# A change to a kernel

A Trainium2 kernel in raw Bass. Each change is traced through the code before it is run; then its result is given, and at the end why.

## The inputs

From the reference program:

~~~python
D_MODEL = 1024
BATCH = 1
SEQ = 512
DEPTH = 1
LRU_WIDTH = 512
LRU_BLOCKS = 8
LRU_BLOCK_DIM = LRU_WIDTH // LRU_BLOCKS
LRU_CONV = 4
LRU_C = 8.0
N_HEADS = 8
HEAD_DIM = 64
ATT_WIDTH = N_HEADS * HEAD_DIM
MIX_WIDTH = LRU_WIDTH + ATT_WIDTH
IN_WIDTH = 2 * LRU_WIDTH + 3 * ATT_WIDTH
MOBA_BLOCK = 256
MOBA_TOPK = 3
Q_CHUNK = 32
D_FF = 3072
FFN_CONV = 3
PLE_DIM = 256
EPS = 1e-6
NEG = -1e30
kernel_name = "hymba_rglru_moba_convffn_ple"
_drawn_inputs = setup_inputs
def setup_inputs(seed: int = 0) -> dict:
    key = jax.random.key(seed)
    ks = jax.random.split(key, 24)
    f32 = jnp.float32
    def nrm(k, shape, scale):
        return jax.random.normal(k, shape, f32) * scale
    def gain(k, shape):
        return 1.0 + 0.05 * jax.random.normal(k, shape, f32)
    u = jax.random.uniform(ks[9], (DEPTH, LRU_WIDTH), f32, 0.9, 0.999)
    a0 = u ** (1.0 / LRU_C)
    lru_lambda = jnp.log(a0) - jnp.log1p(-a0)
    return {
        "x": nrm(ks[0], (BATCH, SEQ, D_MODEL), 1.0),
        "p": nrm(ks[1], (DEPTH, BATCH, SEQ, PLE_DIM), 1.0),
        "ln_mix": gain(ks[2], (DEPTH, D_MODEL)),
        "w_in": nrm(ks[3], (DEPTH, D_MODEL, IN_WIDTH), D_MODEL ** -0.5),
        "conv_w": nrm(ks[4], (DEPTH, LRU_CONV, LRU_WIDTH), LRU_CONV ** -0.5),
        "conv_b": nrm(ks[5], (DEPTH, LRU_WIDTH), 0.01),
        "gate_a_w": nrm(ks[6], (DEPTH, LRU_BLOCKS, LRU_BLOCK_DIM, LRU_BLOCK_DIM), LRU_BLOCK_DIM ** -0.5),
        "gate_a_b": nrm(ks[7], (DEPTH, LRU_WIDTH), 0.01),
        "gate_x_w": nrm(ks[8], (DEPTH, LRU_BLOCKS, LRU_BLOCK_DIM, LRU_BLOCK_DIM), LRU_BLOCK_DIM ** -0.5),
        "gate_x_b": nrm(ks[10], (DEPTH, LRU_WIDTH), 0.01),
        "lru_lambda": lru_lambda,
        "q_gain": gain(ks[11], (DEPTH, HEAD_DIM)),
        "k_gain": gain(ks[12], (DEPTH, HEAD_DIM)),
        "w_out": nrm(ks[13], (DEPTH, MIX_WIDTH, D_MODEL), MIX_WIDTH ** -0.5),
        "ln_ffn": gain(ks[14], (DEPTH, D_MODEL)),
        "w_up": nrm(ks[15], (DEPTH, D_MODEL, 2 * D_FF), D_MODEL ** -0.5),
        "ffn_conv_w": nrm(ks[16], (DEPTH, FFN_CONV, D_FF), FFN_CONV ** -0.5),
        "ffn_conv_b": nrm(ks[17], (DEPTH, D_FF), 0.01),
        "w_down": nrm(ks[18], (DEPTH, D_FF, D_MODEL), D_FF ** -0.5),
        "ln_ple": gain(ks[19], (DEPTH, D_MODEL)),
        "w_ple_gate": nrm(ks[20], (DEPTH, D_MODEL, D_MODEL), D_MODEL ** -0.5),
        "w_ple_proj": nrm(ks[21], (DEPTH, PLE_DIM, D_MODEL), PLE_DIM ** -0.5),
    }
def setup_inputs(seed=0):
    import zlib
    import numpy as np
    out = dict(_drawn_inputs(seed))
    spreads = {}
    factors = {'gate_a_b': 64.0,
     'gate_x_b': 60.922,
     'q_gain': 6.474,
     'k_gain': 7.162,
     'ffn_conv_b': 8.0,
     'ln_ple': 7.356,
     'conv_b': 2.798}
    for name, (base, spread) in spreads.items():
        noise = np.random.default_rng([zlib.crc32(name.encode()), seed]).standard_normal(out[name].shape)
        drawn = base * np.exp(spread * noise) if base else spread * noise
        out[name] = __import__('jax').numpy.asarray(drawn.astype(out[name].dtype))
    for name, factor in factors.items():
        out[name] = (out[name] * factor).astype(out[name].dtype)
    return out
~~~

## The kernel

This version passes the check below. Parts that the changes do not touch are left out, as marked.

~~~python
from contextlib import ExitStack
import concourse.bass as bass
from concourse import mybir
F32 = mybir.dt.float32
F32R = mybir.dt.float32r
I32 = mybir.dt.int32
ALU = mybir.AluOpType
ACT = mybir.ActivationFunctionType
AX = mybir.AxisListType
P = 128
T = 512
TT = T // P
# ... lines 13 to 15 left out
LT = LRU // P
# ... lines 17 to 20 left out
FT = FF // P
# ... lines 22 to 26 left out
KB = 1024
# ... lines 28 to 34 left out
C_UP = C_OA + 4
PHASES = 3
PH_CHUNKS = 2 * FT // PHASES + KD
PH_PAIRS = FT // PHASES // 2
C_PP = C_UP + PHASES * PH_CHUNKS
# ... lines 40 to 42 left out
V_LN_MIX, V_CONV_W, V_CONV_B, V_BA, V_BX, V_LAM = 0, 8, 24, 28, 32, 40
V_LN_FFN, V_LN_PLE, V_QG, V_KG, NA = 44, 52, 60, 61, 62
V_FCW, V_FCB, NB = NA, NA + 3 * FT, 4 * FT
# ... lines 46 to 73 left out
HALF = T // 2
# ... lines 75 to 79 left out
def down_index(c):
    ph, i = divmod(c - C_UP, PH_CHUNKS)
    return ph * KD + i - 16 if 0 <= ph < PHASES and i >= 16 else None
def whole_count(c):
    if c < C_UP:
        return c - (RING - 1)
    return c - (RING - 1) - KD * min((c - C_UP) // PH_CHUNKS, PHASES)
def slope(h):
    return 2.0 ** (-8.0 * (h + 1) / HEADS)
def build(nc, x, x_t, p_t, lead_in, weights, vectors, gates, out):
    with ExitStack() as ctx:
# ... lines 91 to 94 left out
        def sem(name):
            return ctx.enter_context(nc.semaphore(name))
# ... lines 97 to 102 left out
        BIG = 96 * KB
# ... lines 104 to 125 left out
        ahi = at("ahi", [P, PH_PAIRS, 7, HALF], BIG, F32R)
        alo = at("alo", [P, PH_PAIRS, 7, HALF], BIG + 28 * KB, F32R)
# ... lines 128 to 137 left out
        ts = at("ts", [P, 5, HALF], 207 * KB)
# ... lines 139 to 187 left out
        wg_ok = sem("wg_ok")
        ident_ok, dist_ok, pool_step = sem("ident_ok"), sem("dist_ok"), sem("pool_step")
        sp_step, sp_ok = sem("sp_step"), sem("sp_ok")
        exp_lam, exp_ok_lru, row_sq = sem("exp_lam"), sem("exp_ok_lru"), sem("row_sq")
        u_hi, u_lo = sem("u_hi"), sem("u_lo")
        ss_step, ms_ok, std_ok, rstd_ok = sem("ss_step"), sem("ms_ok"), sem("std_ok"), sem("rstd_ok")
        ones_ok, rstd_split, acc_split = sem("ones_ok"), sem("rstd_split"), sem("acc_split")
        diag_ok, bc_done, rbc_ok = sem("diag_ok"), sem("bc_done"), sem("rbc_ok")
        lx_ok = sem("lx_ok")
        xs_ok, tap_ok, conv_step, gs_ok, gelu_ok = (sem(n) for n in ("xs_ok", "tap_ok", "conv_step", "gs_ok", "gelu_ok"))
        gw_hi, gw_lo, xc_hi, xc_lo = sem("gw_hi"), sem("gw_lo"), sem("xc_hi"), sem("xc_lo")
        gates_done, r_ok, i_ok, tanh_ok, sqrt_ok = (sem(n) for n in ("gates_done", "r_ok", "i_ok", "tanh_ok", "sqrt_ok"))
        den_ok, lru_step, y_ok, y_hi, y_lo = (sem(n) for n in ("den_ok", "lru_step", "y_ok", "y_hi", "y_lo"))
        sq_ok, red_ok, qk_step, qk_ms, qk_std, qk_norm_ok = (
            sem(n) for n in ("sq_ok", "red_ok", "qk_step", "qk_ms", "qk_std", "qk_norm_ok"))
        qk_t, qkT_hi, qkT_lo = sem("qk_t"), sem("qkT_hi"), sem("qkT_lo")
        q_out, q_low, q_up = sem("q_out"), sem("q_low"), sem("q_up")
        k_out = [sem(f"k_out{p}") for p in range(1, PAIRS)]
        k_two = [sem(f"k_two{p}") for p in range(1, PAIRS)]
        low_ok = sem("low_ok")
        v_rows, s_mid, v_hi, v_lo, qg_ok = sem("v_rows"), sem("s_mid"), sem("v_hi"), sem("v_lo"), sem("qg_ok")
        s_done, logit_ok, exp_ok, rinv_ok, prob_ok, top_ok = (
            sem(n) for n in ("s_done", "logit_ok", "exp_ok", "rinv_ok", "prob_ok", "top_ok"))
        pt_done, prT_hi, prT_lo, pv_done = (sem(n) for n in ("pt_done", "prT_hi", "prT_lo", "pv_done"))
        pv_moved, att_ok, att_hi, att_lo = (sem(n) for n in ("pv_moved", "att_ok", "att_hi", "att_lo"))
        half_done = sem("half_done")
        part_ok = sem("part_ok")
        res_add = sem("res_add")
# ... lines 216 to 221 stand in the diff
        last_done, left_out = sem("last_done"), sem("left_out")
        gate_ok, sig_ok, mul_ok, fin_ok, out_done = (sem(n) for n in ("gate_ok", "sig_ok", "mul_ok", "fin_ok", "out_done"))
        block = ctx.enter_context(nc.Block())
        @block.sync
        def _(sp):
            def load(c, s):
                if isinstance(c, int) and c < 2 * RING:
                    sp.wait_ge(half_lo, 2 * (c - RING) + 3)
                elif isinstance(c, int) and down_index(c - RING) is not None:
                    sp.wait_ge(d_lo, 2 * (down_index(c - RING) + 1))
                    sp.wait_ge(w_sum, 2 * (down_index(c - RING) + 1))
                elif isinstance(c, int):
                    sp.wait_ge(w_lo, whole_count(c - RING))
                else:
                    sp.wait_ge(w_lo, c - (2 * RING - 1))
                sp.dma_start(raw[s][:, :], weights[bass.ds(c * P, P), :]).then_inc(raw_in[s], 16)
            def load_slab(k):
                sp.dma_start(res[:, k, :], x_t[:, k, :]).then_inc(slab_in[k], 16)
            def load_x(j):
                sp.dma_start(xtok[:, j, :], x[j * P:(j + 1) * P, :]).then_inc(x_in[j], 16)
            def load_half(k):
                half_cols = slice((k % 2) * LRU, (k % 2 + 1) * LRU)
                sp.dma_start(raw[k // 2][:, half_cols], weights[(k // 2) * P:(k // 2 + 1) * P, half_cols]).then_inc(half_in[k], 16)
            load_slab(0)
            sp.dma_start(raw[0][:, 2 * P:LRU], weights[0:P, 2 * P:LRU]).then_inc(half_in[KD], 16)
            load_slab(1)
            load_half(1)
            load_slab(2)
            load_half(2)
            sp.dma_start(vec[:, :], vectors[:, :]).then_inc(vec_in, 16)
# ... lines 252 to 266 left out
            sp.dma_start(gw[:, :, :], gates[:, :, :]).then_inc(gw_in, 16)
            for m in range(1, LT):
                load(C_GL + m, m)
            with sp.Fori(2, C_OL // RING) as i:
# ... lines 271 to 275 left out
            sp.wait_ge(qkT_lo, PAIRS)
            for p in range(1, PAIRS):
                sp.dma_start(q_spare[p][upper, :].bitcast(F32), qT[0][lower, p, :].bitcast(F32)).then_inc(q_out, 16)
            sp.wait_ge(q_out, 16 * (PAIRS - 1))
            for p in range(1, PAIRS):
                sp.dma_start(qT[0][lower, p, :].bitcast(F32), qT[1][upper, p, :].bitcast(F32)).then_inc(q_low, 16)
            load(C_OL + 3, (C_OL + 3) % RING)
            sp.wait_ge(q_low, 16 * (PAIRS - 1))
            for p in range(1, PAIRS):
                sp.dma_start(qT[1][upper, p, :].bitcast(F32), q_spare[p][upper, :].bitcast(F32)).then_inc(q_up, 16)
            load(C_OA, C_OA % RING)
            sp.wait_ge(q_up, 16 * (PAIRS - 1))
            def key_out(p):
                sp.wait_ge(qkT_lo, PAIRS + p + 1)
                for half in (upper, lower):
                    sp.dma_start(k_more[p][half, :, :].bitcast(F32), kT[p][lower, :, :].bitcast(F32)).then_inc(k_out[p - 1], 16)
            def key_twice(p):
                sp.wait_ge(k_out[p - 1], 32)
                sp.dma_start(kT[p][lower, :, :].bitcast(F32), kT[p][upper, :, :].bitcast(F32)).then_inc(k_two[p - 1], 16)
            key_out(1)
            key_out(2)
            key_twice(1)
            load(C_OA + 1, (C_OA + 1) % RING)
            key_out(3)
            key_twice(2)
            load(C_OA + 2, (C_OA + 2) % RING)
            key_twice(3)
            load(C_OA + 3, (C_OA + 3) % RING)
# ... lines 304 to 310 stand in the diff
                sp.dma_start(out[:, m, :], fin[:, m, :]).then_inc(out_done, 16)
            sp.wait_ge(fin_ok, KD)
            sp.dma_start(out[:, KD - 1, T // 2:T], fin[:, KD - 1, T // 2:T]).then_inc(out_done, 16)
            sp.wait_ge(out_done, 16 * (KD + 1))
        @block.gpsimd
        def _(pool):
            nc.gpsimd.memset(ones[:, :], 1.0).then_inc(ident_ok, 1)
            nc.gpsimd.memset(ident[:, :], 0.0).then_inc(pool_step, 1)
            pool.wait_ge(pool_step, 1)
            nc.gpsimd.affine_select(out=ident[:, :], in_=ident[:, :], compare_op=ALU.not_equal, fill=1.0, base=0,
                                    pattern=[[-1, P]], channel_multiplier=1).then_inc(ident_ok, 1)
            nc.gpsimd.iota(iota[:, :], pattern=[[1, T]], base=-(T - P), channel_multiplier=-1).then_inc(pool_step, 1)
            pool.wait_ge(pool_step, 2)
            nc.gpsimd.tensor_copy(dist[:, :], iota[:, :]).then_inc(pool_step, 1)
            pool.wait_ge(pool_step, 3)
            nc.gpsimd.affine_select(out=dist[:, :], in_=dist[:, :], compare_op=ALU.is_ge, fill=NEG, base=T - P,
                                    pattern=[[-1, T]], channel_multiplier=1).then_inc(dist_ok, 1)
            def lo_part(c, s):
                pool.wait_ge(w_hi, whole_count(c) if isinstance(c, int) else c - (RING - 1))
                nc.gpsimd.tensor_tensor(wlo[s][:, 0:CW // 2], raw[s][:, 0:CW // 2], whi[s][:, 0:CW // 2].bitcast(F32), ALU.subtract)
                nc.gpsimd.tensor_tensor(wlo[s][:, CW // 2:CW], raw[s][:, CW // 2:CW], whi[s][:, CW // 2:CW].bitcast(F32),
                                        ALU.subtract).then_inc(w_lo, 1)
            for n in range(KD + 1):
                k = max(n - 1, 0)
                w = slice(n * 2 * P if n else P, (n + 1) * 2 * P) if n < 2 else slice((k % 2) * LRU, (k % 2 + 1) * LRU)
                pool.wait_ge(half_hi, n + 1)
                nc.gpsimd.tensor_tensor(wlo[k // 2][:, w], raw[k // 2][:, w] if n else lead[:, KD + P:KD + 2 * P],
                                        whi[k // 2][:, w].bitcast(F32), ALU.subtract).then_inc(half_lo, 1)
# ... lines 339 to 353 left out
                nc.gpsimd.tensor_copy(whi[s][:, :], raw[s][:, :]).then_inc(w_hi, 1)
                lo_part(c, s)
            pool.wait_ge(prob_ok, 4)
            both_parts(C_OA, 0)
            pool.wait_ge(prob_ok, 6)
            both_parts(C_OA + 1, 1)
            att_split(0)
            pool.wait_ge(prob_ok, 10)
            both_parts(C_OA + 2, 2)
            att_split(1)
            pool.wait_ge(prob_ok, 14)
            both_parts(C_OA + 3, 3)
            att_split(2)
            def first_sum(n):
                c = down_chunk(n)
                s, quarter = c % RING, raw[c % RING][:, :].rearrange("p (b w) -> p b w", w=HALF)
                pool.wait_ge(raw_in[s], 16 * (c // RING))
                if n >= RING:
                    pool.wait_ge(x_low[n % RING], 16 * (n // RING))
                nc.gpsimd.tensor_tensor(ws[n % RING][:, 4, :], quarter[:, 2, :], quarter[:, 3, :], ALU.add).then_inc(s1_ok, 1)
            def down_low(n):
                s = down_chunk(n) % RING
                pool.wait_ge(d_hi, 4 * n + 1)
                nc.gpsimd.tensor_tensor(wlo[s][:, 0:CW // 2], raw[s][:, CW // 2:CW], whi[s][:, 0:CW // 2].bitcast(F32),
                                        ALU.subtract).then_inc(d_lo, 1)
                pool.wait_ge(d_hi, 4 * n + 2)
                nc.gpsimd.tensor_tensor(wlo[s][:, CW // 2:CW], ws[n % RING][:, 0:2, :].rearrange("p b w -> p (b w)"),
# ... lines 381 to 388 stand in the diff
                    lo_part(c, c % RING)
# ... lines 390 to 395 stand in the diff
            left = slice(0, T // 2)
            pool.wait_ge(mul_ok, KD)
            nc.gpsimd.tensor_tensor(fin[:, KD - 1, left], sg[:, KD - 1, left], res[:, KD - 1, left], ALU.add).then_inc(left_out, 1)
        @block.scalar
        def _(act):
            act.dma_start(lead[:, :], lead_in[:, :]).then_inc(half_in[0], 16)
            def hi_part(c, s, use_done=True):
                act.wait_ge(raw_in[s], (c - s) * (16 // RING) if not isinstance(c, int) else 16 * (c // RING))
                if use_done:
                    act.wait_ge(chunk_done, c - (RING - 1))
                nc.scalar.activation(whi[s][:, :], raw[s][:, :], ACT.Copy).then_inc(w_hi, 1)
            def square_x(j):
                act.wait_ge(x_in[j], 16)
                if j:
                    act.wait_ge(row_sq, j - 1)
                nc.scalar.activation(junk[0][:, :], xtok[:, j, :], ACT.Square, accum_out=ss1[:, j:j + 1]).then_inc(row_sq, 1)
            def norm_x(c):
                act.wait_ge(slab_in[c], 16)
                nc.scalar.activation(uhi[:, c, :], res[:, c, :], ACT.Copy,
                                     scale=lead[:, c:c + 1]).then_inc(u_hi, 1)
            def hi_half(k):
                h = slice((k % 2) * LRU, (k % 2 + 1) * LRU)
                act.wait_ge(half_in[k], 16)
                nc.scalar.activation(whi[k // 2][:, h], raw[k // 2][:, h], ACT.Copy).then_inc(half_hi, 1)
            act.wait_ge(ident_ok, 1)
            nc.scalar.activation(ones_r[:, :], ones[:, :], ACT.Copy).then_inc(ones_ok, 1)
            act.wait_ge(half_in[0], 16)
            norm_x(0)
            act.wait_ge(half_hi, 2)
            for k in range(1, KD):
                norm_x(k)
                hi_half(k)
                if k == 4:
                    act.wait_ge(sp_step, 1)
                    nc.scalar.activation(e4, az4, ACT.Exp, scale=-1.0).then_inc(exp_lam, 1)
# ... lines 431 to 438 left out
            for j in range(TT):
                nc.scalar.activation(diag_hi[:, j * P:(j + 1) * P], ident[:, :], ACT.Copy,
                                     scale=rstd_hi[:, j:j + 1].bitcast(F32)).then_inc(diag_ok, 1)
            for j in range(TT):
                nc.scalar.activation(diag_lo[:, j * P:(j + 1) * P], ident[:, :], ACT.Copy, scale=rstd_lo[:, j:j + 1]).then_inc(diag_ok, 1)
            hi_part(5, 1)
            hi_part(6, 2)
            def tap(m):
                act.wait_ge(xs_ok, m + 1)
                nc.scalar.activation(bank[m][:, :], lq[:, m, :], ACT.Identity,
                                     bias=vec[:, V_CONV_B + m:V_CONV_B + m + 1],
                                     scale=vec[:, V_CONV_W + 3 * LT + m:V_CONV_W + 3 * LT + m + 1]).then_inc(tap_ok, 1)
            def keep_conv(m):
                act.wait_ge(conv_step, 3 * (m + 1))
                if m < 2:
                    nc.scalar.activation(xchi[:, m, :], bank[m][:, :], ACT.Copy).then_inc(xc_hi, 1)
                nc.scalar.activation(lx[:, m, :], bank[m][:, :], ACT.Copy).then_inc(lx_ok, 1)
            def hi_conv(m):
                act.wait_ge(lx_ok, m + 1)
                act.wait_ge(gates_done, 2)
                nc.scalar.activation(xchi[:, m % 2, :], lx[:, m, :], ACT.Copy).then_inc(xc_hi, 1)
# ... lines 460 to 464 left out
            nc.scalar.activation(gwhi[:, :, :], gw[:, :, :], ACT.Copy).then_inc(gw_hi, 1)
# ... lines 466 to 479 left out
            for m in range(LT):
                act.wait_ge(gates_done, m + 1)
                b = 4 + 2 * (m % 2)
                for e in range(2):
                    r = slice(DH * e, DH * (e + 1))
                    nc.scalar.activation(lt[r, m, :], bank[b + e][r, :], ACT.Tanh, bias=hb12[r, m:m + 1], scale=0.5).then_inc(r_ok, 1)
                for e in range(2):
                    r, of = slice(DH * e, DH * (e + 1)), slice(DH * (1 - e), DH * (2 - e))
                    nc.scalar.activation(li[r, m, :], bank[b + e][of, :], ACT.Tanh,
                                         bias=hb12[of, LT + 2 * m + e:LT + 2 * m + e + 1], scale=0.5).then_inc(i_ok, 1)
# ... lines 490 to 494 left out
                nc.scalar.activation(lq[:, m, :], lt[:, m, :], ACT.Exp, bias=spe4[:, m:m + 1], scale=spe4[:, m:m + 1]).then_inc(exp_ok_lru, 1)
                act.wait_ge(exp_ok_lru, m + 1)
                nc.scalar.activation(lt[:, m, :], lt[:, m, :], ACT.Tanh, bias=sp4[:, m:m + 1], scale=sp4[:, m:m + 1]).then_inc(tanh_ok, 1)
                hi_part(12 + m, m)
            def qk_squares(w):
                act.wait_ge(rstd_ok, 1)
                act.wait_ge(chunk_done, C_Q + 4 * (w + 1))
                for j in range(TT):
                    if w:
                        act.wait_ge(red_ok, j + 1)
                    nc.scalar.activation(tmp[:, j, :], bank[4 * w + j][:, :], ACT.Square, scale=rstd1[:, j:j + 1]).then_inc(sq_ok, 1)
# ... lines 506 to 508 left out
            def qk_turned(w):
                if w == 0:
                    act.wait_ge(qg_ok, HEADS)
                for r in range(PAIRS):
                    act.wait_ge(qk_t, PAIRS * w + r + 1)
                    gain = qg4[:, r:r + 1] if w == 0 else vec[:, V_KG:V_KG + 1]
                    nc.scalar.activation(kT[r][:, 0, :] if w else qT[0][:, r, :], bank[4 * w + r][:, :], ACT.Copy, scale=gain).then_inc(qkT_hi, 1)
            qk_squares(0)
            for m in range(LT):
                act.wait_ge(den_ok, m + 1)
                nc.scalar.activation(lt[:, m, :], lt[:, m, :], ACT.Sqrt, scale=0.25).then_inc(sqrt_ok, 1)
# ... lines 520 to 527 left out
            for m in range(LT):
                act.wait_ge(y_ok, m + 1)
                nc.scalar.activation(mixhi[:, m, :], lq[:, m, :], ACT.Copy).then_inc(y_hi, 1)
# ... lines 531 to 535 left out
            nc.scalar.activation(e4, az4, ACT.Exp, scale=-1.0)
            def exps(st, some=slice(0, 4)):
                for n, (e, i, _, _) in list(enumerate(parts(st)))[some]:
                    v = prob[(2 * (st // 2) + e) % 4][:, S_OFF[i]:S_OFF[i] + (i + 1) * P]
                    act.wait_ge(logit_ok, parts_upto(st) + n + 1)
                    nc.scalar.activation(v, v, ACT.Exp, bias=sm[:, st % 2, n:n + 1], scale=-1.0,
                                         accum_out=sm[:, st % 2, 10 + n:11 + n]).then_inc(exp_ok, 1)
            def top_scale(st):
                act.wait_ge(rinv_ok, st + 1)
                for n, (e, i, _, _) in enumerate(parts(st)):
                    if i >= TT - 2:
                        v = prob[(2 * (st // 2) + e) % 4][:, S_OFF[i]:S_OFF[i] + (i + 1) * P]
                        nc.scalar.activation(v, v, ACT.Copy, scale=sm[:, st % 2, 15 + n:16 + n]).then_inc(top_ok, 1)
            for n, j in enumerate(V_ORDER):
# ... lines 550 to 553 left out
                nc.scalar.activation(vs[:, j, :, 0:DH], bank[j][:, :].rearrange("p (h d) -> p h d", d=DH), ACT.Copy,
                                     scale=rstd1[:, j:j + 1]).then_inc(v_hi, 1)
            hi_part(23, 3)
            def move_values(h):
# ... lines 558 to 561 left out
                nc.scalar.activation(tmp[to:to + DH, 2, :], bank[PV_BANK][of:of + DH, :], ACT.Copy).then_inc(pv_moved, 1)
            def hi_att(pair):
                act.wait_ge(att_ok, 2 * pair + 2)
                nc.scalar.activation(mixhi[:, LT + pair, :], tmp[:, 3, :], ACT.Copy).then_inc(att_hi, 1)
# ... lines 566 to 569 left out
            for h in range(HEADS):
                for part, (c0, b, w, _) in enumerate(TURNED):
# ... lines 572 to 574 left out
                    nc.scalar.activation(prThi[h % 2][:, c0:c0 + w], bank[b][:, 0:w], ACT.Copy).then_inc(prT_hi, 1)
# ... lines 576 to 587 left out
            def norm_hi(m):
                act.wait_ge(res_add, m + 1)
                nc.scalar.activation(uhi[:, m, :], res[:, m, :], ACT.Copy,
                                     scale=vec[:, m + V_LN_FFN:m + V_LN_FFN + 1]).then_inc(u_hi, 1)
            def square(m):
                if m >= 4:
                    act.wait_ge(acc_ok, m - 3)
                nc.scalar.activation(tmp[:, m % 4, :], res[:, m, :], ACT.Square).then_inc(sqr, 1)
            for s in range(4):
                norm_hi(2 * s)
                norm_hi(2 * s + 1)
                hi_part(C_UP + s, s)
                if s < 2:
                    square(2 * s)
                    square(2 * s + 1)
            for m in range(4, KD):
                square(m)
            hi_part(C_UP + RING, 0)
            hi_part(C_UP + RING + 1, 1)
            hi_part(C_UP + RING + 2, 2)
            act.wait_ge(ms_ok, 2)
            nc.scalar.activation(rbc[:, :], rbc[:, :], ACT.Sqrt).then_inc(std_ok, 1)
            def tap_up(f):
                act.wait_ge(g_out, f + 1)
                nc.scalar.activation(ytile[f % 4], up_bank(f, 0), ACT.Identity, bias=0.0,
                                     scale=vec[:, f + V_FCW + 2 * FT:f + V_FCW + 2 * FT + 1]).then_inc(f_tap, 1)
            def gelu_up(f):
                act.wait_ge(f_conv, f * 2 + 2)
                nc.scalar.activation(ytile[f % 4], ytile[f % 4], ACT.Gelu_apprx_tanh,
                                     bias=vec[:, f + V_FCB:f + V_FCB + 1]).then_inc(f_gelu, 1)
            def act_pair(pair):
                act.wait_ge(f_prod, 2 * pair + 2)
                act.wait_ge(chunk_done, C_UP + pair // PH_PAIRS * PH_CHUNKS)
# ... lines 621 to 626 stand in the diff
                act.wait_ge(raw_in[s], 16 * (c // RING))
                act.wait_ge(chunk_done, c - (RING - 1))
                nc.scalar.activation(whi[s][:, 0:CW // 2], raw[s][:, CW // 2:CW], ACT.Copy).then_inc(d_hi, 1)
                act.wait_ge(w_sum, 2 * n + 1)
                nc.scalar.activation(whi[s][:, CW // 2:CW], sums[:, 0:2 * HALF], ACT.Copy).then_inc(d_hi, 1)
                act.wait_ge(w_sum, 2 * n + 2)
                act.wait_ge(s1_ok, n + 1)
                nc.scalar.activation(xhi[s][:, :], sums[:, 2 * HALF:5 * HALF], ACT.Copy).then_inc(d_hi, 1)
                act.wait_ge(d_hi, 4 * n + 3)
                nc.scalar.activation(xlo[s][:, :], xhi[s][:, :].bitcast(F32), ACT.Copy, scale=-1.0).then_inc(d_hi, 1)
            def high(c):
                if down_index(c) is None:
                    hi_part(c, c % RING)
                else:
                    down_high(down_index(c))
            def norm_ple(j):
                act.wait_ge(d_step, 6 * (4 * (PHASES - 1) + j + 1))
                for m in (2 * j, 2 * j + 1):
                    nc.scalar.activation(uhi[:, m, :], res[:, m, :], ACT.Copy,
                                         scale=vec[:, V_LN_PLE + m:V_LN_PLE + m + 1]).then_inc(u_hi, 1)
                    act.wait_ge(acc_ok, KD + m - 1)
                    nc.scalar.activation(tmp[:, 2 + m % 2, :], res[:, m, :], ACT.Square).then_inc(sqr, 1)
            for ph in range(PHASES):
                for p in range(PH_PAIRS):
                    pair = ph * PH_PAIRS + p
                    f, c = 2 * pair, up_chunk(2 * pair, 0)
                    tap_up(f)
# ... lines 654 to 664 left out
                for i in range(KD):
                    high(down_chunk(ph * KD + i) + RING)
                    if ph == PHASES - 1:
                        if i == 3:
                            norm_ple(0)
                        elif i == 4:
                            norm_ple(1)
                        elif i == 5:
                            act.wait_ge(p_in, 16)
                            act.wait_ge(x_low[0], 16 * 2 * PHASES)
                            act.wait_ge(d_lo, 2 * (PHASES * KD - 3))
                            for k in range(2):
                                nc.scalar.activation(pThi[:, k, :], ptok[:, k, :], ACT.Copy).then_inc(p_hi, 1)
                        elif i == 6:
                            norm_ple(2)
                        elif i == 7:
                            norm_ple(3)
            def keep_pp(t):
# ... lines 683 to 686 left out
                nc.scalar.activation(pp[:, t, :], mbank[t][:, :], ACT.Copy).then_inc(pp_ok, 1)
# ... lines 688 to 704 left out
        def _(dve):
# ... lines 706 to 723 left out
            V.tensor_tensor_reduce(junk[1][:, :], xtok[:, 1, :], xtok[:, 1, :], 1.0, 0.0, ALU.mult, ALU.add,
# ... lines 725 to 727 left out
            V.tensor_scalar(ss1, ss1, 1.0 / D, EPS, ALU.mult, ALU.add).then_inc(ms_ok, 1)
# ... lines 729 to 740 left out
            step(V.tensor_scalar(w4, e4, 2.0, None, ALU.add))
# ... lines 742 to 745 left out
            for k in range(15, 1, -2):
                step(V.scalar_tensor_tensor(h4, h4, 1.0 / k, q4, ALU.add, ALU.mult))
            step(V.scalar_tensor_tensor(h4, h4, 1.0, s4, ALU.add, ALU.mult))
            step(V.tensor_scalar(z4, lam4, -1.0, 0.0, ALU.mult, ALU.max))
            step(V.scalar_tensor_tensor(z4, h4, 2.0, z4, ALU.mult, ALU.add))
# ... lines 751 to 755 left out
            def conv(m):
                dve.wait_ge(tap_ok, m + 1)
                for k in range(1, 4):
                    w = V_CONV_W + (3 - k) * LT + m
                    V.scalar_tensor_tensor(bank[m][:, k:T], lq[:, m, 0:T - k], vec[:, w:w + 1], bank[m][:, k:T],
                                           ALU.mult, ALU.add).then_inc(conv_step, 1)
# ... lines 762 to 797 left out
            def den(m):
                dve.wait_ge(i_ok, 2 * m + 2)
                dve.wait_ge(lx_ok, m + 1)
                lru_next(V.scalar_tensor_tensor(li[:, m, :], li[:, m, :], 1.0, lx[:, m, :], ALU.add, ALU.mult))
                dve.wait_ge(tanh_ok, m + 1)
                V.scalar_tensor_tensor(lx[:, m, :], lq[:, m, :], 1.0, lt[:, m, :], ALU.add, ALU.mult).then_inc(den_ok, 1)
                dve.wait_ge(den_ok, m + 1)
                lru_next(V.tensor_scalar(lx[:, m, :], lx[:, m, :], -1.0, 1.0, ALU.mult, ALU.add))
            def scan(m):
                dve.wait_ge(sqrt_ok, m + 1)
                lru_next(V.scalar_tensor_tensor(lt[:, m, :], lq[:, m, :], 1.0, lt[:, m, :], ALU.add, ALU.mult))
                lru_next(V.memset(lt[:, m, 0:1], 0.5))
                lru_next(V.tensor_tensor(li[:, m, :], li[:, m, :], lt[:, m, :], ALU.mult))
                lru_next(V.tensor_tensor_scan(lt[:, m, :], lx[:, m, :], li[:, m, :], 0.0, ALU.mult, ALU.add))
# ... lines 812 to 816 left out
            def qk_sums(w):
                for j in range(TT):
                    dve.wait_ge(sq_ok, TT * w + j + 1)
                    V.tensor_reduce(ssq[:, w, j * HEADS:(j + 1) * HEADS], tmp[:, j, :].rearrange("p (h d) -> p h d", d=DH),
                                    AX.X, ALU.add).then_inc(red_ok, 1)
                dve.wait_ge(red_ok, TT * (w + 1))
                V.tensor_scalar(ssq[:, w, :], ssq[:, w, :], 1.0 / DH, EPS, ALU.mult, ALU.add).then_inc(qk_ms, 1)
# ... lines 824 to 862 left out
            def logits(st):
# ... lines 864 to 871 left out
                for n, (e, i, b, c0) in enumerate(parts(st)):
# ... lines 873 to 876 left out
                    if p and i == 0:
                        V.tensor_tensor(v, bank[b][:, P:2 * P], far, ALU.add).then_inc(low_ok, 1)
                        dve.wait_ge(low_ok, st - 1)
                        far = v
                    V.tensor_tensor_reduce(v, bank[b][:, c0:c0 + w], far, -slope(2 * p + e), -3.0 * NEG, ALU.add, ALU.min,
# ... lines 882 to 892 left out
            def add_lru(m):
# ... lines 894 to 897 left out
                V.tensor_tensor(res[:, m, :], res[:, m, :], bank[FILL_BANK[m]][:, :], ALU.add).then_inc(part_ok, 1)
# ... lines 899 to 917 left out
            def add_values(h):
# ... lines 919 to 922 left out
                V.tensor_tensor(tmp[r, 3, :], bank[PV_BANK][r, :], tmp[r, 2, :], ALU.add).then_inc(att_ok, 1)
# ... lines 924 to 938 left out
            def add_square(m):
# ... lines 940 to 942 left out
                else:
                    dve.wait_ge(acc_ok, m)
                    V.tensor_tensor(acc[:, :], acc[:, :], tmp[:, m % 4, :], ALU.add).then_inc(acc_ok, 1)
            dve.wait_ge(part_ok, KD)
            for s in range(4):
                dve.wait_ge(chunk_done, C_OA + s + 1)
                for m in (2 * s, 2 * s + 1):
                    V.tensor_tensor(res[:, m, :], res[:, m, :], bank[OA_BANK[m]][:, :], ALU.add).then_inc(res_add, 1)
# ... lines 951 to 956 left out
                dve.wait_ge(acc_ok, n * KD)
                V.tensor_copy(acc_hi[:, :], acc[:, :]).then_inc(acc_split, 1)
                dve.wait_ge(acc_split, 2 * n - 1)
                V.tensor_tensor(acc_lo[:, :], acc[:, :], acc_hi[:, :].bitcast(F32), ALU.subtract).then_inc(acc_split, 1)
            split_sum(1)
            dve.wait_ge(sos_done, 1)
            V.tensor_scalar(rbc[:, :], mbank[7][:, :], 1.0 / D, EPS, ALU.mult, ALU.add).then_inc(ms_ok, 1)
            dve.wait_ge(std_ok, 2)
            V.reciprocal(rbc[:, :], rbc[:, :]).then_inc(rbc_ok, 1)
            dve.wait_ge(rbc_ok, 2)
            def up_gate(f):
                dve.wait_ge(chunk_done, up_chunk(f, 0) + 1)
                V.tensor_tensor(up_bank(f, 0), up_bank(f, 0), rbc[:, :], ALU.mult).then_inc(g_out, 1)
            def up_conv(f):
                g, y = up_bank(f, 0), ytile[f % 4]
                dve.wait_ge(f_tap, f + 1)
                for k in range(1, 3):
                    w = f + V_FCW + (2 - k) * FT
                    V.scalar_tensor_tensor(y[:, k:T], g[:, 0:T - k], vec[:, w:w + 1], y[:, k:T], ALU.mult, ALU.add).then_inc(f_conv, 1)
                    dve.wait_ge(f_conv, f * 2 + k)
            def up_value(f):
                dve.wait_ge(chunk_done, up_chunk(f, 1) + 1)
                V.tensor_tensor(up_bank(f, 1), up_bank(f, 1), rbc[:, :], ALU.mult).then_inc(v_out, 1)
            def up_product(f):
                dve.wait_ge(v_out, f + 1)
                dve.wait_ge(f_gelu, f + 1)
                V.tensor_tensor(ytile[f % 4], up_bank(f, 1), ytile[f % 4], ALU.mult).then_inc(f_prod, 1)
# ... lines 984 to 991 stand in the diff
            def low_plain(pair):
                dve.wait_ge(act_hi, 2 * pair + 1)
                V.tensor_tensor(alo[:, pair % PH_PAIRS, 0:2, :], yquad[pair % 2][:, 0:4:3, :], ahi[:, pair % PH_PAIRS, 0:2, :].bitcast(F32),
                                ALU.subtract).then_inc(act_lo, 1)
            def low_sums(pair):
                dve.wait_ge(act_hi, 2 * pair + 2)
                dve.wait_ge(t_ok, 3 * (pair + 1))
                V.tensor_tensor(alo[:, pair % PH_PAIRS, 2:7, :], ts[:, :, :], ahi[:, pair % PH_PAIRS, 2:7, :].bitcast(F32),
                                ALU.subtract).then_inc(act_lo, 1)
            def weight_sums_1(n):
                c = down_chunk(n)
                s, quarter = c % RING, raw[c % RING][:, :].rearrange("p (b w) -> p b w", w=HALF)
                dve.wait_ge(raw_in[s], 16 * (c // RING))
                if n >= RING:
                    dve.wait_ge(d_lo, 2 * (n - RING + 1))
                    dve.wait_ge(x_low[n % RING], 16 * (n // RING))
                V.tensor_tensor(ws[n % RING][:, 0:2, :], quarter[:, 0:2, :], quarter[:, 2:4, :], ALU.subtract).then_inc(w_sum, 1)
            def weight_sums_2(n):
                quarter = raw[down_chunk(n) % RING][:, :].rearrange("p (b w) -> p b w", w=HALF)
                V.tensor_tensor(ws[n % RING][:, 2:4, :], quarter[:, 0:2, :], quarter[:, 3:1:-1, :], ALU.add).then_inc(w_sum, 1)
            def combine(n):
                j = n % 4
                r = res[:, 2 * j:2 * j + 2, :].rearrange("p m (h w) -> p (m h) w", w=HALF)
                b0, b1, b2, b3 = SETS[j % 2]
                dve.wait_ge(chunk_done, down_chunk(n // 4 * KD + DOWN.index((j, 1))) + 1)
                def add(k, at_, src, op):
                    if k >= 2:
                        dve.wait_ge(d_step, 6 * n + k)
                    return V.tensor_tensor(r[:, at_, :], r[:, at_, :], src, op).then_inc(d_step, 1)
                def both(b, half):
                    return cell[:, 2 * b + half, :].unsqueeze(1).to_broadcast([P, 2, HALF])
                corners = slice(0, 4, 3)
                add(0, slice(1, 3), cell[:, 2 * b0 + 1:2 * b1 + 1:2 * (b1 - b0) - 1, :], ALU.add)
                add(1, corners, both(b3, 0), ALU.add)
                add(2, slice(0, 3, 2), both(b1, 1), ALU.subtract)
                add(3, slice(1, 4, 2), cell[:, 2 * b0:2 * b0 + 2, :], ALU.add)
                add(4, corners, cell[:, 2 * b2:2 * b2 + 2, :], ALU.add)
                add(5, corners, cell[:, 2 * b0:2 * b1 + 1:2 * (b1 - b0), :], ALU.subtract)
            def finish_ple(j):
                for m in (2 * j, 2 * j + 1):
                    dve.wait_ge(u_hi, 2 * KD + m + 1)
                    V.scalar_tensor_tensor(ulo[:, m, :], res[:, m, :], vec[:, V_LN_PLE + m:V_LN_PLE + m + 1],
                                           uhi[:, m, :].bitcast(F32), ALU.mult, ALU.subtract).then_inc(u_lo, 1)
                    dve.wait_ge(sqr, KD + m + 1)
                    dve.wait_ge(acc_ok, KD + m)
                    V.tensor_tensor(acc[:, :], acc[:, :], tmp[:, 2 + m % 2, :], ALU.add).then_inc(acc_ok, 1)
            dve.wait_ge(acc_ok, KD)
            for ph in range(PHASES):
                n0 = ph * KD
                for p in range(PH_PAIRS):
                    pair = ph * PH_PAIRS + p
# ... lines 1043 to 1050 stand in the diff
                    if p >= 2:
                        weight_sums_1(n0 + 2 * p - 4)
                        weight_sums_2(n0 + 2 * p - 4)
                    up_gate(f + 1)
                    up_conv(f + 1)
                    if p >= 2:
                        weight_sums_1(n0 + 2 * p - 3)
                        weight_sums_2(n0 + 2 * p - 3)
                    up_value(f + 1)
                    up_product(f + 1)
                    pair_sums(pair)
                    low_plain(pair)
                weight_sums_1(n0 + 4)
                low_sums(pair)
                weight_sums_2(n0 + 4)
                if ph == PHASES - 1:
                    V.memset(acc[:, :], 0.0).then_inc(lru_step, 1)
                    dve.wait_ge(lru_step, n_step[0] + 1)
                weight_sums_1(n0 + 5)
                weight_sums_2(n0 + 5)
                combine(4 * ph)
                weight_sums_1(n0 + 6)
                weight_sums_2(n0 + 6)
                combine(4 * ph + 1)
                weight_sums_1(n0 + 7)
                weight_sums_2(n0 + 7)
                if ph < PHASES - 1:
                    combine(4 * ph + 2)
                    combine(4 * ph + 3)
            finish_ple(0)
            combine(4 * ph + 2)
            dve.wait_ge(x_low[1], 16 * 2 * PHASES)
# ... lines 1083 to 1086 left out
            combine(4 * ph + 3)
# ... lines 1088 to 1091 left out
            V.tensor_scalar(rbc[:, :], mbank[7][:, :], 1.0 / D, EPS, ALU.mult, ALU.add).then_inc(ms_ok, 1)
# ... lines 1093 to 1097 left out
            def finish(n, m, c, projected):
# ... lines 1099 to 1101 left out
                V.tensor_tensor(fin[:, m, c], sg[:, m, c], res[:, m, c], ALU.add).then_inc(fin_ok, 1)
# ... lines 1103 to 1122 left out
        def _(pe):
            mm = nc.tensor.matmul
            def three(o, ahi, alo, bhi, blo, start, stop, shared=False):
                mm(o, ahi, bhi, start=start, stop=False, skip_group_check=shared)
                mm(o, ahi, blo, start=False, stop=False, skip_group_check=shared)
                return mm(o, alo, bhi, start=False, stop=stop, skip_group_check=shared)
# ... lines 1129 to 1138 left out
            def tokens(c, s, o, vhi, vlo, k0, start, stop, rows=None, between=None):
                pe.wait_ge(w_lo, c - (RING - 1))
                for j in range(TT):
# ... lines 1142 to 1147 left out
                    elif rows:
# ... lines 1149 to 1252 left out
            def scores(st):
# ... lines 1254 to 1257 left out
                elif st:
                    return stacked_scores(st)
                for half, term, i, b, c0 in score_order():
# ... lines 1261 to 1271 left out
                    elif i in (1, 3) and term == 2:
# ... lines 1273 to 1300 left out
            def out_lru(h):
# ... lines 1302 to 1306 left out
                elif h == 1:
                    pe.wait_ge(v_lo, TT)
                elif h == 2:
# ... lines 1310 to 1336 left out
            for h in range(HEADS):
# ... lines 1338 to 1342 left out
                elif h == 5:
                    out_att(0, (0, 1))
                    out_att(1, (0,))
                elif h == 6:
# ... lines 1347 to 1373 left out
                         before=channel_sum if s == 3 else None)
            for s in range(4):
                if s == 3:
                    pe.wait_ge(ms_ok, 2)
                channels(C_UP + 4 + s, s, mbank[4 + s][:, :], uhi, ulo, 0, KD, True, True)
            def up_pair(pair):
                ph, p = divmod(pair, PH_PAIRS)
                for t in range(2):
                    for half in range(2):
                        f = 2 * pair + t
                        c = up_chunk(f, half)
                        if p >= 2:
                            pe.wait_ge(*((f_conv, 2 * f - 6), (f_prod, f - 3))[half])
                        elif t == 0 and half == 0:
                            pe.wait_ge(d_step, 6 * (4 * (ph - 1) + 3 + p))
                        channels(c, c % RING, mbank[4 * (p % 2) + 2 * t + half][:, :], uhi, ulo, 0, KD, True, True)
            def down(n):
                ph, i = divmod(n, KD)
                j, h = DOWN[i]
                s = down_chunk(n) % RING
                if h == 0 and j < 2:
                    pe.wait_ge(f_conv, 16 * ph + 12 + 4 * j)
                    pe.wait_ge(f_prod, 8 * ph + 6 + 2 * j)
                elif h == 0:
                    pe.wait_ge(d_step, 6 * (4 * ph + j - 1))
                b0, b1, b2, b3 = SETS[j % 2]
                products = ((2 * b2, whi, wlo, 3, T7), (2 * b2 + 1, whi, wlo, 2, T6), (2 * b0 + 1, whi, wlo, 0, T3),
# ... lines 1401 to 1407 stand in the diff
                        pe.wait_ge(x_low[s], 16 * (n // RING + 1))
                    for k in range(2):
                        w = slice((q % 4) * HALF + k * P, (q % 4) * HALF + (k + 1) * P)
                        first = h == 0 and at_ // 2 not in begun
                        begun.add(at_ // 2)
                        last = three(cell[:, at_, :], high[s][:, w], low[s][:, w], ahi[:, 2 * h + k, x, :], alo[:, 2 * h + k, x, :],
                                     first, h == 1 and k == 1, True)
                last.then_inc(chunk_done, 1)
            for pair in range(2, PH_PAIRS):
                up_pair(pair)
            for ph in range(PHASES):
                for n in range(KD * ph, KD * (ph + 1)):
                    down(n)
                if ph < PHASES - 1:
                    for pair in range(PH_PAIRS * (ph + 1), PH_PAIRS * (ph + 2)):
                        up_pair(pair)
            def project(s, t, o, c):
                for k in range(2):
                    w = slice(k * T + t * P, k * T + (t + 1) * P)
                    last = three(o, whi[s][:, w], wlo[s][:, w], pThi[:, k, c], pTlo[:, k, c], k == 0, k == 1)
                return last
            pe.wait_ge(p_lo, 2)
            pe.wait_ge(d_step, 6 * (4 * PHASES - 1))
            pe.wait_ge(w_lo, whole_count(C_PP))
            for t in range(TT):
                last = project(C_PP % RING, t, mbank[t][:, :], slice(0, T))
                last.then_inc(pp_done if t < TT - 1 else chunk_done, 1)
            def gate_first(k):
# ... lines 1436 to 1441 left out
            for m in range(KD - 1):
                if m < TT:
                    pe.wait_ge(pp_ok, m + 1)
                else:
                    pe.wait_ge(d_step, 24 * PHASES)
# ... lines 1447 to 1458 left out
def kernel(**inputs):
# ... lines 1460 to 1473 left out
    for ph in range(PHASES):
        chunks += [chunk(w_up, 0, KD, half * FF + f * P, P) for f in range(8 * ph, 8 * (ph + 1)) for half in range(2)]
        for j, h in DOWN:
            quarters = w_down.reshape(PHASES, 2, 2, 2, P, D // HALF, 2, P)[ph, h, :, :, :, j]
# ... lines 1478 to 1489 left out
        pair = (a["gate_a_w"][b], a["gate_x_w"][b])
# ... lines 1491 to 1503 left out
~~~

## The check

Each version is built for the chip and then run in the instruction-level simulator with its race detector on. The run must end, and the outputs must be finite and agree with the reference within bounds. A version can fail by a data race, a semaphore race, a deadlock, NaN or inf, wrong values, a read of memory that it has not written, or a refusal by the build. The simulator fills memory that was never written with NaN and refuses most reads of bytes that still belong to an earlier tile. The race detector takes semaphore waits and drains, with what follows from them, as order. Queue order serves between TensorE's matmuls and transposes, except in the row-tile case below; on another engine it does not order a compute instruction's write after an earlier compute instruction's read, whatever the distance. It also counts as data races, when nothing orders them, two engines on one PSUM bank and 32-partition quadrant, reads included; two matmuls from different row tiles of one tiling mode into one bank and quadrant; and two Pool instructions in which different Q7 cores both read or both write the same 16 partitions, the cores being counted from each operand's start partition. A wait on an engine's compute instruction covers its earlier compute instructions. Most reads of SBUF or PSUM bytes last written under another tensor's name are refused, padding included.

## Change 1, to the kernel above

~~~diff
--- before.py
+++ after.py
@@ -216,6 +216,7 @@
         sqr, acc_ok, sos_done = sem("sqr"), sem("acc_ok"), sem("sos_done")
         g_out, f_tap, f_conv, f_gelu, v_out, f_prod, t_ok, act_hi, act_lo = (
             sem(n) for n in ("g_out", "f_tap", "f_conv", "f_gelu", "v_out", "f_prod", "t_ok", "act_hi", "act_lo"))
+        t_neg, t_low = sem("t_neg"), sem("t_low")
         w_sum, s1_ok, d_hi, d_lo, d_step = (sem(n) for n in ("w_sum", "s1_ok", "d_hi", "d_lo", "d_step"))
         x_low = [sem(f"x_low{s}") for s in range(RING)]
         p_hi, p_lo, pp_done, pp_ok = (sem(n) for n in ("p_hi", "p_lo", "pp_done", "pp_ok"))
@@ -304,7 +305,7 @@
             for c in range(C_UP, N_CHUNKS):
                 load(c, c % RING)
                 if c == C_PP + 1:
-                    sp.wait_ge(act_lo, 2 * PHASES * PH_PAIRS)
+                    sp.wait_ge(act_lo, 5 * PHASES)
                     sp.dma_start(ptok[:, :, :], p_t[:, :, :]).then_inc(p_in, 16)
             for m in range(KD - 1):
                 sp.wait_ge(fin_ok, m + 1)
@@ -381,8 +382,14 @@
                                         whi[s][:, CW // 2:CW].bitcast(F32), ALU.subtract).then_inc(d_lo, 1)
                 pool.wait_ge(d_hi, 4 * n + 4)
                 pool.dma_start(xlo[s][:, :], ws[n % RING][:, 2:5, :].rearrange("p b w -> p (b w)"), accum_op=ALU.add).then_inc(x_low[s], 16)
+            def act_low(pair):
+                n = pair - pair // PH_PAIRS
+                pool.wait_ge(t_neg, n + 1)
+                pool.dma_start(alo[:, pair % PH_PAIRS, 2:7, :], ts[:, :, :], accum_op=ALU.add).then_inc(t_low, 16)
             for ph in range(PHASES):
                 for i in range(16):
+                    if i in (9, 13):
+                        act_low(ph * PH_PAIRS + i // 4 - 2)
                     if i == 14:
                         first_sum(KD * ph)
                     c = C_UP + ph * PH_CHUNKS + i
@@ -390,6 +397,8 @@
                 for i in range(KD):
                     if i < KD - 1:
                         first_sum(KD * ph + i + 1)
+                    if i == 1:
+                        act_low(ph * PH_PAIRS + 2)
                     down_low(KD * ph + i)
             for c in range(C_PP, N_CHUNKS):
                 lo_part(c, c % RING)
@@ -621,6 +630,10 @@
                 nc.scalar.activation(ahi[:, pair % PH_PAIRS, 0:2, :], yquad[pair % 2][:, 0:4:3, :], ACT.Copy).then_inc(act_hi, 1)
                 act.wait_ge(t_ok, 3 * (pair + 1))
                 nc.scalar.activation(ahi[:, pair % PH_PAIRS, 2:7, :], ts[:, :, :], ACT.Copy).then_inc(act_hi, 1)
+                if pair % PH_PAIRS < PH_PAIRS - 1:
+                    act.wait_ge(act_hi, 2 * pair + 2)
+                    nc.scalar.activation(alo[:, pair % PH_PAIRS, 2:7, :], ahi[:, pair % PH_PAIRS, 2:7, :].bitcast(F32), ACT.Copy,
+                                         scale=-1.0).then_inc(t_neg, 1)
             def down_high(n):
                 c = down_chunk(n)
                 s, sums = c % RING, ws[n % RING][:, :, :].rearrange("p b w -> p (b w)")
@@ -984,8 +997,10 @@
             def pair_sums(pair):
                 yq = yquad[pair % 2]
                 dve.wait_ge(f_prod, 2 * pair + 2)
-                if pair:
-                    dve.wait_ge(act_lo, 2 * pair)
+                if pair % PH_PAIRS:
+                    dve.wait_ge(t_low, 16 * (pair - pair // PH_PAIRS))
+                elif pair:
+                    dve.wait_ge(act_lo, 5 * pair // PH_PAIRS)
                 V.tensor_tensor(ts[:, 0:2, :], yq[:, 0:4:2, :], yq[:, 1:4:2, :], ALU.add).then_inc(t_ok, 1)
                 V.tensor_tensor(ts[:, 2:4, :], yq[:, 0:2, :], yq[:, 2:4, :], ALU.subtract).then_inc(t_ok, 1)
                 V.tensor_tensor(ts[:, 4, :], yq[:, 0, :], yq[:, 3, :], ALU.add).then_inc(t_ok, 1)
@@ -1043,8 +1058,6 @@
                     f = 2 * pair
                     last = p == PH_PAIRS - 1
                     up_gate(f)
-                    if p:
-                        low_sums(pair - 1)
                     up_conv(f)
                     up_value(f)
                     up_product(f)
@@ -1401,7 +1414,8 @@
                             (2 * b1 + 1, whi, wlo, 1, T4), (2 * b0, xhi, xlo, 5, B22), (2 * b1, xhi, xlo, 4, B11),
                             (2 * b3, xhi, xlo, 6, T1))
                 pe.wait_ge(d_lo, 2 * (n + 1))
-                pe.wait_ge(act_lo, 2 * (PH_PAIRS * ph + 2 * h + 2))
+                pe.wait_ge(act_lo, 5 * ph + (2, 5)[h])
+                pe.wait_ge(t_low, 16 * (3 * ph + 2 + h))
                 begun = set()
                 for at_, high, low, q, x in products:
                     if q == 5:
~~~

### Trace

1. Hunks in order.
   - Adds semaphores `t_neg` and `t_low`.
   - The `ptok` load waits `act_lo` 15 instead of 24.
   - Pool gains `act_low(pair)`: an accumulating DMA from `ts` into `alo[:, p, 2:7, :]`, placed at i = 9 and 13 of the up loop and at i = 1 of the down loop.
   - ACT `act_pair` gains a write of -`ahi` into `alo[:, p, 2:7, :]` for p < 3.
   - DVE `pair_sums` waits `t_low`, or `act_lo` for the first pair of a later phase.
   - DVE loses `low_sums(pair - 1)`.
   - PE `down` waits `act_lo` 5ph+2 or 5ph+5, and `t_low`.

2. Constants. FF = 3072 gives FT = 24, so PH_PAIRS = 4, PH_CHUNKS = 24, KD = 8. Chunks 0..15 of a phase are up chunks (four per pair) and 16..23 are down chunks.

3. `act_lo` counts. Each phase has `low_plain` for p = 0..3, then one `low_sums(pair)` after the loop, with `pair` at p = 3. That is 5 per phase, in order plain0, plain1, plain2, plain3, sums3. The h = 0 products read pairs 0 and 1 (`2 * h + k`) and wait 5ph+2: plain0 and plain1. The h = 1 products wait 5ph+5, everything. The last phase ends at 15, which is `5 * PHASES`. `pair_sums(4)` waits 5 and `pair_sums(8)` waits 10, both whole phases. The counts agree.

4. `t_neg` and `t_low` counts. Pairs 0,1,2,4,5,6,8,9,10 get the new path. `n = pair - pair // 4` gives 0,1,2,3,4,5,6,7,8, so waits 1..9 name the right ACT writes. `pair_sums(1)` waits 16, (2) 32, (3) 48, (5) 64, (7) 96, (11) 144: each equals the DMAs before it. PE waits 32 or 48 in phase 0 and 128 or 144 in phase 2. `i // 4 - 2` is 0 at i = 9 and 1 at i = 13; pair 2 comes in the down loop. No count is off.

5. Can `t_low` be met by mixed increments? The Trainium skill's DMA page warns that two DMAs in flight on one semaphore can fill a count early. DMA 1 is issued after `t_neg` 2. That ACT write follows `t_ok` 6, which follows `pair_sums(1)`, which waited `t_low` 16. DMA 2 likewise follows 32. DMA for pair 4 follows `pair_sums(4)`, which waited `act_lo` 5, which came after `low_sums(3)` on DVE, itself after DVE's wait for 48. Only one is ever in flight. The other Pool DMAs use `x_low`. Closed.

6. `ts` reuse. Readers of `ts` for pair 0 are the ACT copy into `ahi` and the DMA. `pair_sums(1)` waits `t_low` 16; that DMA waited `t_neg`, which ACT raised after `act.wait_ge(act_hi, 2 * pair + 2)`. Both reads precede the overwrite. For pair 3 the readers are ACT and DVE `low_sums(3)`, and `pair_sums(4)` waits `act_lo` 5; `low_sums` waited `act_hi` 8. The DMA's read of fresh `ts` is ordered by ACT's `t_ok` wait before `t_neg`.

7. The removed `low_sums(pair - 1)` also carried an `act_hi` wait of 2*pair. Does `ytile` lose cover? ACT reads `yquad` for its plain copy, counted 2*pair+1, and `low_plain` still waits that. `tap_up` two pairs later waits `g_out`, raised by DVE after `low_plain`. That protects both the ACT read and the DVE reads. The PE reads of `ahi[..., 2:7]` now rely on `t_low`, whose chain includes `act_hi` 2*pair+2. Pair 3 still has `act_lo` 5. Nothing is uncovered.

8. `alo` write order. ACT writes -`ahi`, Pool waits `t_neg`, the DMA adds `ts`, PE waits `t_low`: the result is ts - ahi. In phase 1, ACT overwrites pair 0's slot only after `chunk_done` C_UP + 24, so all phase-0 `down` matmuls are finished, and those waited 48 on `t_low`. DVE `low_plain` writes 0:2 and the new path 2:7, which are disjoint. For the first trip, `chunk_done` C_UP and `f_prod` 2 precede the ACT write into the region, as they do for `ahi`. The lines naming its earlier tenants are left out. Their PE readers are behind `chunk_done`, and DVE work before the phase loop is behind `f_prod`.

9. Operand legality. The copy is SBUF to SBUF on ACT, reading `ahi` as F32 and writing F32R, as `xlo` does. The DMA accumulates, and also casts F32 to float32r; the DMA page of the Trainium skill ties both to the GpSimd queue, which is where it is issued. Shapes are [128, 5, 256] on both sides, partitions in dim 0, distinct destination elements, 1280 elements per partition. The accumulate's read-modify-write has no other access of those bytes in flight.

10. Deadlock, pairs 0 and 1. Pool holds before `lo_part` of chunk 9 until `t_neg` 1. `act_pair(0)` needs `f_prod` 2, hence chunks 0..3, whose low parts are done. `pair_sums(1)` needs the DMA issued after `lo_part(8)`, so ACT must make high part 8 before it blocks on `t_ok` 6. The order inside ACT lines 654 to 664 is left out. The printed prologue stops at chunk 6 and the down loop resumes at chunk 20, so the four iterations supply 7..19. By the `c + RING` pattern the iteration of pair 1 makes 8..11. High part 8 needs chunk 4 complete, which Pool already served. For pair 2, `t_low` 32 needs `lo_part(12)`, and high 12 belongs to pair 2's iteration and needs chunk 8 complete: no loop seen.

11. Deadlock, pair 3. `pair_sums(3)` needs 48. The DMA comes after `lo_part(14)`, `lo_part(15)`, `first_sum(0)`, `first_sum(1)`, `down_low(0)`, `first_sum(2)`. Loads 16, 17, 18 need the low parts of 12, 13, 14, all done. `down_low(0)` needs `d_hi` 4, so ACT's `down_high(0)`, which wants chunk 12 complete, `w_sum` 2 (made by DVE at p = 2) and `s1_ok` 1. DVE before `pair_sums(3)` also runs `weight_sums_1(3)`, needing raw chunk 19, hence `lo_part(15)`: done before. High 16 belongs to pair 3's iteration; `act_pair(3)` blocks on `t_ok` 12 only after it if that order holds. In phase 1, `first_sum(8)` wants `x_low[0]` 32, from n = 4, already issued, and `weight_sums_1(11)` wants `d_lo` 16 and `x_low[3]` 32, from n = 7. No cycle on the printed lines.

12. `ptok` at `act_lo` 15 follows `low_sums(11)`, whose DVE stream had waited `act_hi` 24 and `t_low` 144, so reads of `ts` and `yquad` by ACT, DVE and the last DMA are behind it.

13. Weighing. The riskiest new access is the Pool DMA reading `ts` and updating `alo`, closed by `pair_sums` waiting `t_low` and by PE's `t_low` wait. The remaining doubt is a cycle through the unseen ACT order. The forecast is that the version passes.

Verdict before the run: it passes the check (chance of passing: 86 in 100).

### Result

The version passed the check. It also gave the right result on a Trainium2 chip.

## Why change 1 passed

A near version deadlocked:

~~~text
DeadlockException: Deadlock detected!
simulate(): machine quiescent with 43 timeline(s) still parked — deadlock:
  core 0 I-1546: parked on SemWait { wait: SyncWait { sync_type: semaphore, id: 224, ant_name: Some("f_prod"), wait_mode: sem_ge_imm, wait_value: Some(6), wait_reg: None }, receive_overhead_ns: 4 }
  core 0 I-2741: parked on SemWait { wait: SyncWait { sync_type: semaphore, id: 109, ant_name: Some("raw_in1"), wait_mode: sem_ge_imm, wait_value: Some(176), wait_reg: None }, receive_overhead_ns: 7 }
[cut]
~~~

From that version to this one:

~~~diff
--- before.py
+++ after.py
@@ -389,6 +389,6 @@
             for ph in range(PHASES):
                 for i in range(16):
-                    if i % 4 == 1 and i > 1:
-                        act_low(ph * PH_PAIRS + i // 4 - 1)
+                    if i in (9, 13):
+                        act_low(ph * PH_PAIRS + i // 4 - 2)
                     if i == 14:
                         first_sum(KD * ph)
@@ -398,4 +398,6 @@
                     if i < KD - 1:
                         first_sum(KD * ph + i + 1)
+                    if i == 1:
+                        act_low(ph * PH_PAIRS + 2)
                     down_low(KD * ph + i)
             for c in range(C_PP, N_CHUNKS):
~~~

The tightest place is where Pool waits for pair 2's `t_neg`. That increment needs `act_pair(2)`, which waits `f_prod` 6. On DVE, `up_product(5)` makes the sixth, and it stands behind `weight_sums_1(1)`, which waits for the raw data of phase chunk 17. By the code of `load`, chunk 17 waits for the low part of chunk 13.

The near version called `act_low(2)` at i = 13, before `lo_part` of chunk 13, and so closed that cycle. Its message fits. `f_prod` 6 is likely ACT in `act_pair(2)`, though PE's `down(0)` waits for the same value. `raw_in1` 176 is 16 × 11, the eleventh multiple on slot 1, likely chunk 17 in `weight_sums_1(1)`; `C_UP` is not printed, and 28 would fit.

Here `if i in (9, 13)` issues only pairs 0 and 1 in the up loop. Pair 1 needs `f_prod` 4, and DVE runs no weight sums at p = 0 or 1. `if i == 1:` issues pair 2 after all sixteen low parts, so chunks 17 to 19 can load. `pair_sums(3)` still gets `t_low` 48 before it overwrites `ts`. The rule comes from the code: a blocking wait on an in-order queue must not depend on work further down that queue.

The trace in hindsight. The forecast was right. Step 11 decided it, by placing pair 2's DMA after `lo_part(15)` and noting that load 17 needs the low part of 13. It never followed `f_prod` 6 back through `weight_sums_1(1)`, the edge that deadlocked the near version, so it cleared this place without naming the danger.

Step 8 is false where it says of all phase-0 `down` matmuls "those waited 48 on `t_low`": those with h = 0 wait 16 × 2 = 32, and only h = 1 waits 48.

Steps 10 and 11 guessed ACT's order from the left-out part of its pair loop, and step 8 left the region's earlier tenants open. The pass settles both doubts for the simulator; the right result on the chip was given separately.

To carry over. When a blocking wait is added to an engine that also frees ring slots, trace what the awaited increment needs, including loads that another engine waits for earlier in its own queue, and check that none needs a slot freed after the new wait.
